# A change to a kernel

A Trainium2 kernel in raw Bass. Each change is traced through the code before it is run; then its result is given, and at the end why.

## The inputs

From the reference program:

~~~python
D_MODEL = 1024
BATCH = 1
SEQ = 256
DEPTH = 2
N_META = 16
Q_BLOCK = 128
N_BRANCH = 4
BRANCH_WIDTH = 512
A_HEADS = 4
A_HEAD_DIM = 64
A_V_DIM = 2 * A_HEAD_DIM
B_HEADS = 4
B_KEY_DIM = 64
B_VAL_DIM = 128
B_GATE_RANK = 16
B_GATE_TAU = 16.0
B_CHUNK = 64
C_HEADS = 4
C_Q_RANK = 256
C_KV_RANK = 128
C_NOPE_DIM = 128
C_ROPE_DIM = 64
C_V_DIM = 128
ROPE_THETA = 10000.0
D_Q_HEADS = 8
D_KV_HEADS = 2
D_HEAD_DIM = 64
WINDOW = 128
N_BUCKETS = 32
MAX_DISTANCE = 128
N_BIAS_COLS = 2 * A_HEADS + D_Q_HEADS
D_FF = 2816
CONV_WIDTH = 3
NORM_EPS = 1e-6
NEG_INF = -1e30
IN_WIDTHS = (
    A_HEADS * 2 * A_HEAD_DIM,
    A_HEADS * 2 * A_HEAD_DIM,
    A_HEADS * A_V_DIM,
    B_HEADS * B_KEY_DIM,
    B_HEADS * B_KEY_DIM,
    B_HEADS * B_VAL_DIM,
    B_HEADS * B_VAL_DIM,
    2 * B_GATE_RANK,
    C_Q_RANK,
    C_KV_RANK,
    C_ROPE_DIM,
    D_Q_HEADS * D_HEAD_DIM,
    D_KV_HEADS * D_HEAD_DIM,
    D_KV_HEADS * D_HEAD_DIM,
    N_BRANCH * D_MODEL,
)
HEAD_DIM = 64
def setup_inputs(seed=0):
    out = dict(first_inputs(seed))
    for name, value in second_inputs(seed + 1).items():
        if name != "x":
            out[name + "_2"] = value
    return out
def setup_inputs(seed=0):
    import zlib
    import numpy as np
    out = dict(_drawn_inputs(seed))
    spreads = {}
    factors = {'mla_q_norm': 7.054,
     'mla_kv_norm': 4.128,
     'swa_sinks': 8.0,
     'ffn1_norm_2': 8.0,
     'mix_norm_2': 4.497,
     'ffn2_norm_2': 8.0,
     'ret_gn_2': 8.0,
     'final_norm_2': 2.773}
    for name, (base, spread) in spreads.items():
        noise = np.random.default_rng([zlib.crc32(name.encode()), seed]).standard_normal(out[name].shape)
        drawn = base * np.exp(spread * noise) if base else spread * noise
        out[name] = jnp.asarray(drawn.astype(out[name].dtype))
    for name, factor in factors.items():
        out[name] = (out[name] * factor).astype(out[name].dtype)
    return out
~~~

## The kernel

This version passes the check below. Parts that the changes do not touch are left out, as marked.

~~~python
import math
import numpy as np
import concourse.bass as bass
from concourse import mybir
from contextlib import ExitStack
F32 = mybir.dt.float32
F32R = mybir.dt.float32r
ACT = mybir.ActivationFunctionType
ALU = mybir.AluOpType
AX = mybir.AxisListType
DM = 1024
T1 = 272
TP = 288
QT = 96
T2 = 256
DFF = 2816
NFF = DFF // 128
LB = 559
EPS = 1e-6
# ... lines 20 to 25 stand in the diff
_n = 0
for _k, _c in WIN_TILES.items():
    WIN_AT[_k] = _n
    _n += _c
NRAW, NSPL = 4, 3
# ... lines 31 to 60 left out
def constants():
    c0, c1, c2 = {}, {}, {}
# ... lines 63 to 65 left out
    c0["eps"] = np.tile(np.array([[EPS, GEPS, 1.0, 0.0]], np.float32), (128, 1))
# ... lines 67 to 121 left out
        self.count, self.value = count, value
class Instruction:
    def __init__(self, fn):
        self.fn, self.sem, self.by, self.mark = fn, None, 0, None
    def then_inc(self, count, by=1):
        assert self.sem is None
        count.value += by
        self.sem, self.by, self.mark = count.sem, by, Mark(count, count.value)
        return self.mark
    def emit(self, eng):
        i = self.fn(eng)
        if self.sem is not None:
            i.then_inc(self.sem, self.by)
# ... lines 135 to 140 stand in the diff
            top[m.count] = max(m.value, top.get(m.count, 0))
        for count, value in top.items():
            if self.seen.get(count, 0) < value:
                self.seen[count] = value
                self.items.append(Mark(count, value))
    def put(self, fn):
# ... lines 147 to 152 stand in the diff
    def matmul(self, *a, **k):
        return self.put(lambda e: e.matmul(*a, **k))
    def memset(self, *a, **k):
        return self.put(lambda e: e.memset(*a, **k))
    def reciprocal(self, *a, **k):
        return self.put(lambda e: e.reciprocal(*a, **k))
    def scalar_tensor_tensor(self, *a, **k):
        return self.put(lambda e: e.scalar_tensor_tensor(*a, **k))
# ... lines 161 to 164 left out
    def tensor_scalar(self, *a, **k):
        return self.put(lambda e: e.tensor_scalar(*a, **k))
    def tensor_tensor(self, *a, **k):
        return self.put(lambda e: e.tensor_tensor(*a, **k))
    def tensor_tensor_reduce(self, *a, **k):
        return self.put(lambda e: e.tensor_tensor_reduce(*a, **k))
    def tensor_tensor_scan(self, *a, **k):
        return self.put(lambda e: e.tensor_tensor_scan(*a, **k))
# ... lines 173 to 178 stand in the diff
            if isinstance(i, Instruction) and i.by < 16:
                return i.mark or i.then_inc(self.own)
        return None
# ... lines 182 to 187 left out
def flat(marks):
    out = []
    for m in marks:
        if isinstance(m, (list, tuple)):
# ... lines 192 to 195 left out
class Ring:
    def __init__(self, bufs):
        self.bufs, self.free, self.n = bufs, [[] for _ in bufs], 0
    def take(self):
        i = self.n % len(self.bufs)
        self.n += 1
        free = self.free[i]
        assert free is not None, "a buffer that was not given back"
        self.free[i] = None
        return i, self.bufs[i], free
    def give(self, i, *toks):
        self.free[i] = flat(toks)
class Core:
# ... lines 209 to 214 stand in the diff
        t = (ctx or self.ctx).enter_context(self.nc.sbuf_tensor(name, shape, dt))
        return t[tuple(slice(None) for _ in shape)]
    def count(self, name):
        if name not in self.counts:
            self.counts[name] = Count(self.ctx.enter_context(self.nc.semaphore("s_" + name)))
        return self.counts[name]
    def load(self, queue, count, dst, src):
        return queue.dma_start(dst, src).then_inc(count, 16)
    def weights_init(self):
        self.raw = [self.sb(f"raw{i}", [128, 1024]) for i in range(NRAW)]
        self.whi = [self.sb(f"whi{i}", [128, 1024], F32R) for i in range(NSPL)]
        self.wlo = [self.sb(f"wlo{i}", [128, 1024], F32R) for i in range(NSPL)]
        self.rawsem = [self.count(f"raw{i}") for i in range(NRAW)]
        self.n_dma = self.n_split = self.n_need = 0
        self.split_tok, self.dma_tok, self.used_tok = {}, {}, {}
    def w_dma(self, j):
        name, tile, k0, nk = self.order[j]
        src = self.io[name][tile][:, k0 * 128:(k0 + nk) * 128]
        dst = self.raw[j % NRAW][:, 0:nk * 128]
        free = self.split_tok.get(j - NRAW)
        self.SP.wait(free)
        self.dma_tok[j] = self.load(self.SP, self.rawsem[j % NRAW], dst, src)
    def w_split(self, j):
        nk = self.order[j][3]
        n = nk * 128
        raw, hi, lo = (b[:, 0:n] for b in (self.raw[j % NRAW], self.whi[j % NSPL], self.wlo[j % NSPL]))
        used = self.used_tok.get(j - NSPL)
        self.AC.wait(self.dma_tok[j], used)
        t1 = self.AC.activation(hi, raw, ACT.Copy).then_inc(self.count("w_split_ac"))
# ... lines 244 to 250 stand in the diff
        if self.order is None:
# ... lines 252 to 258 stand in the diff
            self.w_split(self.n_split)
            self.n_split += 1
        return self.whi[i % NSPL], self.wlo[i % NSPL], self.split_tok[i], i
# ... lines 262 to 267 stand in the diff
                wh, wl, ready, i = self.w_need((name, tile, k0, m))
                self.PE.wait(ready, free)
                for k in range(m):
                    self.PE.wait(x_after(k0 + k) if callable(x_after) else x_after)
                    a, b = wh[:, k * 128:(k + 1) * 128], wl[:, k * 128:(k + 1) * 128]
                    h, l = xh[:, k0 + k, :], xl[:, k0 + k, :]
                    begin, end = k0 + k == 0, k0 + k == nk - 1
                    self.PE.matmul(ps[:, 0:T], a, h, start=begin, stop=False)
                    self.PE.matmul(ps[:, 0:T], a, l, start=False, stop=False)
                    last = self.PE.matmul(ps[:, 0:T], b, h, start=False, stop=end)
                tok = last.then_inc(self.count("dense_pe"))
                self.used_tok[i] = tok
            out = evac(n, ps, tok)
# ... lines 281 to 286 stand in the diff
            eng = "ac" if self.flip else "dv"
        if eng == "ac":
            self.AC.wait(*after)
            return self.AC.activation(dst, src, ACT.Copy).then_inc(self.count("copy_ac"))
        if eng == "gp":
            self.GP.wait(*after)
            return self.GP.tensor_copy(dst, src).then_inc(self.count("copy_gp"))
        self.DV.wait(*after)
        return self.DV.tensor_copy(dst, src).then_inc(self.count("copy_dv"))
    def split(self, hi, lo, src, *after, scale=1.0):
        self.AC.wait(*after)
        t1 = self.AC.activation(hi, src, ACT.Copy, scale=scale).then_inc(self.count("split_ac"))
        if scale == 1.0:
            self.DV.wait(t1, *after)
            t2 = self.DV.tensor_tensor(lo, src, hi.bitcast(F32), ALU.subtract).then_inc(self.count("split_dv"))
        else:
            self.DV.wait(t1, *after)
            t2 = self.DV.scalar_tensor_tensor(lo, src, scale, hi.bitcast(F32), ALU.mult,
                                                          ALU.subtract).then_inc(self.count("split_dv"))
        return [t1, t2]
    def rstd(self, dst, ps, n, after, eps=0, use_ln=True):
# ... lines 308 to 310 left out
        t = self.AC.activation(dst, ps, ACT.Ln, bias=c, scale=1.0 / n).then_inc(self.count("rstd_ac"))
        self.AC.wait(t)
        t = self.AC.activation(dst, dst, ACT.Exp, scale=-0.5).then_inc(self.count("rstd_ac"))
        return t
    def sumsq(self, srcs, T, after, parts=128, w=None):
        slot, ps, free = self.dps.take()
        w = self.c0("ones") if w is None else w
        n = len(srcs)
        for k, s in enumerate(srcs):
            qi, sq, qf = self.sqr.take()
            o = sq[:, 0:T]
            self.AC.wait(qf, after[k] if isinstance(after, list) and len(after) == n else after)
            t = self.AC.activation(o, s, ACT.Square).then_inc(self.count("sumsq_ac"))
            self.PE.wait(t, free)
            last = self.PE.matmul(ps[:, 0:T], w, o, start=(k == 0), stop=(k == n - 1)).then_inc(self.count("sumsq_pe"))
            free = None
# ... lines 327 to 335 stand in the diff
            self.acc_tok = self.AC.activation(acc, src, ACT.Square).then_inc(self.count("sq_add_ac"))
            return
# ... lines 338 to 343 stand in the diff
    def rms(self, cols):
# ... lines 345 to 351 stand in the diff
        return t
    def c0(self, k):
        a, n = self.at0[k]
        return self.C0[:, a:a + n]
# ... lines 356 to 361 left out
    def gain(self, k, l):
        a, n, w = self.atg[k]
        return self.G[:, a + l * w:a + (l + 1) * w]
    def wide(self):
        S, f = self.sps.bufs[0], self.sps.take()[2]
        self.narrow_dps = self.dps
        self.dps = Ring(self.dps.bufs + [S[:, i, :] for i in range(3)])
        self.dps.free = self.narrow_dps.free + [f] * 3
    def narrow(self):
        free = self.dps.free
        self.dps = self.narrow_dps
        self.dps.free = free[:3]
        self.sps.give(0, free[3:])
    def norm_in(self, h, T, gname, l, after):
        r = self.rs[:, 0:T]
# ... lines 377 to 406 stand in the diff
        out = []
        for i, (a, n) in enumerate(cuts):
            slot, ps, free = self.tps.take()
            o = ps[0:n, 0:rows]
            self.PE.wait(free, after)
            t = self.PE.transpose(o, src[:, a:a + n], self.c0("ident")[0:rows, 0:rows]).then_inc(self.count("to_tokens_pe"))
            c = self.copy(dst(i), o, t)
# ... lines 414 to 416 left out
    def probs(self, P, pairs, bias, scale, sink, after, pfree):
        slot, S, free = self.sps.take()
        for t in range(3):
            for n, (q, k) in enumerate(pairs):
                self.PE.wait(free, after)
                last = self.PE.matmul(
                    S[0:QT, t, 0:T1], q[:, QT * t:QT * (t + 1)], k[:, 0:T1],
                    start=(n == 0), stop=(n == len(pairs) - 1))
        last = last.then_inc(self.count("probs_pe"))
        si, st, sf = self.stat.take()
        mx, nm, sm, es = (st[0:QT, a:a + 3] for a in (0, 4, 8, 12))
        if bias is None:
            self.DV.wait(last, sf)
            t0 = self.DV.tensor_reduce(mx, S[0:QT, :, 0:T1], AX.X, ALU.max).then_inc(self.count("probs_dv"))
            src = S[0:QT, :, 0:T1]
            bi = None
        else:
            bi, Sb, bf = self.ssb.take()
            for t in range(3):
                self.DV.wait(last, sf, bf)
# ... lines 437 to 441 left out
            src = Sb
# ... lines 443 to 446 left out
        t0 = self.DV.tensor_scalar(nm, mx, -scale, None, ALU.mult).then_inc(self.count("probs_dv"))
        for t in range(3):
            self.AC.wait(t0, pfree)
            te = self.AC.activation(P[:, t, :], src[:, t, :], ACT.Exp, bias=nm[:, t:t + 1],
                                                     scale=scale, accum_out=sm[:, t:t + 1])
# ... lines 452 to 456 left out
        if sink is not None:
            self.AC.wait(t0)
            te = self.AC.activation(es, nm, ACT.Exp, bias=sink).then_inc(self.count("probs_ac"))
        return sm, (es if sink is not None else None), te, si
    def weights_of(self, sm, es, te, mul=None):
        self.DV.wait(te)
        if es is not None:
            te = self.DV.tensor_tensor(sm, sm, es, ALU.add).then_inc(self.count("probs_dv"))
# ... lines 465 to 487 left out
        slot, ps, free = self.dps.take()
# ... lines 489 to 507 left out
        self.xh, self.xl = sb("xh", [128, 8, T1], F32R), sb("xl", [128, 8, T1], F32R)
        self.h = sb("h", [128, 8, T1])
        self.u8 = sb("u8", [128, 8, T1])
        self.rs = sb("rs", [128, T1])
        self.sqr = Ring([sb(f"sq{i}", [128, T1]) for i in range(3)])
        self.accr = Ring([sb(f"acc{i}", [128, T1]) for i in range(2)])
        self.tmp = Ring([sb(f"tmp{i}", [128, T1]) for i in range(4)])
        self.x_free = self.u8_free = self.rs_free = None
        pt = lambda n, s: self.ctx.enter_context(nc.psum_tensor(n, s, F32))[tuple(slice(None) for _ in s)]
        self.dps = Ring([pt(f"pd{i}", [128, 512]) for i in range(3)])
# ... lines 518 to 526 left out
        self.first = [self.const]
        self.s_c1 = self.count("c1")
        self.s_tab, self.s_bias, self.s_out = self.count("tab"), self.count("bias"), self.count("out")
    def bias_tables(self):
        B = self.R1[0:16, 0:2 * LB].rearrange("p (a b) -> p a b", a=2)
# ... lines 532 to 534 left out
        for a, n in ((0, 512), (512, LB - 512)):
            slot, ps, free = self.dps.take()
            self.PE.wait(c, self.first)
# ... lines 538 to 544 left out
        t = self.DV.tensor_tensor(B[:, 1, :], B[:, 1, :], W[0:16, 2, :], ALU.add).then_inc(self.count("bias_tables_dv"))
        for m in range(2):
            src = B[:, m, :].unsqueeze(1).to_broadcast([16, QT, LB])
            self.GP.wait(t)
            d = self.load(self.GP, self.s_tab, self.io["scr"][m], src)
        self.scr_ready = d
    def load_bias(self, dst, m, head0, c0, n, *after):
        scr = self.io["scr"]
        base = (m * 16 + head0) * QT * LB + 95 + c0
        src = bass.AP(tensor=scr.tensor, offset=base, ap=[[LB - 1, QT], [QT * LB, 8], [1, n]])
        self.GP.wait(self.scr_ready, after)
# ... lines 556 to 583 left out
    def evac_to(self, dst, scale, after):
        def f(n, ps, tok):
            d, s = dst(n), ps[:, 0:T1]
            self.flip ^= 1
            if self.flip:
                self.AC.wait(tok, after)
                return self.AC.activation(d, s, ACT.Copy, scale=scale).then_inc(self.count("evac_to_ac"))
            if scale == 1.0:
                self.DV.wait(tok, after)
                return self.DV.tensor_copy(d, s).then_inc(self.count("evac_to_dv"))
            self.DV.wait(tok, after)
            return self.DV.tensor_scalar(d, s, scale, None, ALU.mult).then_inc(self.count("evac_to_dv"))
        return f
    def evac_v(self, dst, cuts, after, outs):
        def f(n, ps, tok):
            ti, tb, tf = self.tmp.take()
            t = self.copy(tb[:, 0:T1], ps[:, 0:T1], tok, tf)
            o = self.to_tokens(tb, lambda i: dst(i, n), cuts, [t, after])
            self.tmp.give(ti, self.PE.mark())
            outs.extend(o)
            return t
# ... lines 605 to 622 left out
    def lam(self, l):
# ... lines 624 to 626 left out
        for i in range(2):
            ti, tb, tf = self.tmp.take()
            self.DV.wait(tf, self.first, self.fence())
            t = self.DV.tensor_tensor_reduce(
                tb[:, 0:64], L[:, 128 * i:128 * i + 64], L[:, 128 * i + 64:128 * i + 128], 1.0, 0.0,
                ALU.mult, ALU.add, v[:, i:i + 1]).then_inc(self.count("lam_dv"))
            self.tmp.give(ti, t)
        self.AC.wait(t)
        t = self.AC.activation(v[:, 2:4], v[:, 0:2], ACT.Exp).then_inc(self.count("lam_ac"))
        self.DV.wait(t)
        t = self.DV.tensor_tensor(v[:, 4:5], v[:, 3:4], v[:, 2:3], ALU.subtract).then_inc(self.count("lam_dv"))
        self.DV.wait(t)
        t = self.DV.tensor_scalar(v[:, 5:6], v[:, 4:5], -lam_init, None, ALU.add).then_inc(self.count("lam_dv"))
        self.lam_tok = t
    def a_attn(self, l):
# ... lines 642 to 647 left out
        self.P.free = own.free + [[self.u8_free], [self.u8_free]]
        turned = None
        for h in range(5):
# ... lines 651 to 669 left out
            if h < 4:
                (p0, P0, s0, t0, i0), (p1, P1, s1, t1, i1) = Ps
                t0 = self.weights_of(s0, None, t0)
                t1 = self.weights_of(s1, None, [t1, self.lam_tok], self.lamv[0:QT, 5:6])
                for t in range(3):
                    self.DV.wait(t0)
                    a = self.DV.tensor_scalar(P0[:, t, :], P0[:, t, :], s0[:, t:t + 1], None, ALU.mult).then_inc(self.count("a_attn_dv"))
                    self.DV.wait(a, t1, self.lam_tok)
# ... lines 678 to 684 left out
        own.free = self.P.free[:2]
        self.u8_free = flat([self.u8_free, self.P.free[2:]])
# ... lines 687 to 693 left out
    def head_norm(self, g, outs, scale, extra):
        rr = []
        self.AC.table(LNEXP)
        for h in range(4):
# ... lines 698 to 700 left out
            t = self.AC.activation(tb[:, 0:T1], ps[:, 0:T1], ACT.Ln,
                                                             bias=self.c0("eps")[:, 0:1], scale=1.0 / 128).then_inc(self.count("head_norm_ac"))
# ... lines 703 to 707 left out
        for h, (ti, tb, t) in enumerate(rr):
            self.AC.wait(t)
            t = self.AC.activation(tb[:, 0:T1], tb[:, 0:T1], ACT.Exp, scale=-0.5).then_inc(self.count("head_norm_ac"))
# ... lines 711 to 721 left out
    def b_in(self, l):
        f = self.r1_free
        Q, K, R, V, BG, QD, KI, KB, DEC, KT = self.carve(self.R1, [
# ... lines 725 to 731 left out
        def silu2(n, ps, tok):
            self.AC.wait(tok, f)
            t = self.AC.activation(R[:, n, :], ps[:, 0:T1], ACT.Tanh, scale=0.5).then_inc(self.count("b_in_ac"))
            self.DV.wait(t)
            return self.DV.scalar_tensor_tensor(R[:, n, :], R[:, n, :], 1.0, ps[:, 0:T1], ALU.add, ALU.mult).then_inc(self.count("b_in_dv"))
# ... lines 737 to 739 left out
    def b_attn(self, l):
        Q, K, R, V, BG, QD, KI, KB, DEC, KT = self.B
        LA, BB = KB[:, 0:4, :], KB[:, 4:8, :]
# ... lines 743 to 746 left out
        for c in range(4):
# ... lines 748 to 752 left out
            t = self.DV.tensor_scalar(QD[:, c, :], ps[:, 0:T1], GB[:, c:c + 1], None, ALU.add).then_inc(self.count("b_attn_dv"))
# ... lines 754 to 756 left out
        t = self.AC.activation(KI, QD, ACT.Abs).then_inc(self.count("b_attn_ac"))
        self.AC.wait(t)
        t = self.AC.activation(KI, KI, ACT.Exp, scale=-1.0).then_inc(self.count("b_attn_ac"))
        self.AC.wait(t)
        t = self.AC.activation(KI, KI, ACT.Ln, bias=one).then_inc(self.count("b_attn_ac"))
        self.DV.wait(t, self.r1_free)
        t = self.DV.scalar_tensor_tensor(LA, QD, 0.0, KI, ALU.min, ALU.subtract).then_inc(self.count("b_attn_dv"))
# ... lines 764 to 777 left out
        tq = self.AC.activation(QD, BB, ACT.Exp, scale=1.0 / 16).then_inc(self.count("b_attn_ac"))
        self.AC.wait(t0)
        tk = self.AC.activation(KI, BB, ACT.Exp, scale=-1.0 / 16).then_inc(self.count("b_attn_ac"))
        kr = []
        for g, (en0, en1) in enumerate(((15, 79), (0, 16))):
# ... lines 783 to 790 left out
            for c in range(2):
                self.DV.wait(t0)
                a = self.DV.tensor_tensor(
                    L2[:, c, 0:16], B2[:, c, 0:16], e0[:, c, :].to_broadcast([128, 16]), ALU.subtract).then_inc(self.count("b_attn_dv"))
                self.DV.wait(t0)
                b = self.DV.tensor_tensor(
                    L2[:, c, 16:T1].rearrange("p (n s) -> p n s", n=4),
                    B2[:, c, 16:T1].rearrange("p (n s) -> p n s", n=4),
                    e1[:, c, :].unsqueeze(2).to_broadcast([128, 4, 64]), ALU.subtract).then_inc(self.count("b_attn_dv"))
# ... lines 800 to 802 left out
        to = self.AC.activation(LA, LA, ACT.Exp, scale=-1.0 / 16).then_inc(self.count("b_attn_ac"))
        for g in range(2):
# ... lines 805 to 807 left out
            self.DV.wait(tq)
# ... lines 809 to 822 left out
        for d in range(2):
            order = list(range(5)) if d == 0 else list(range(4, -1, -1))
            prev = None
            for n in range(4):
# ... lines 827 to 836 left out
                for p in range(2):
                    c = 2 * d + p
                    for r in range(2):
                        rows = slice(64 * r, 64 * r + 64)
                        dst = ST[rows, d, n, p, :]
                        src = ps[rows, p * 256 + r * 128:p * 256 + (r + 1) * 128]
# ... lines 843 to 856 left out
        for ch, (a0, L) in enumerate(self.CCUT):
# ... lines 858 to 878 left out
            first, second = [], []
# ... lines 880 to 903 left out
    def rope(self, dst, x, T, cos, sin, rot, after, wdeps):
        slot, ps, free = self.dps.take()
        self.PE.wait(free, after, wdeps)
        t = self.PE.matmul(ps[:, 0:T], rot, x, start=True, stop=True).then_inc(self.count("rope_pe"))
        ti, tb, tf = self.tmp.take()
        self.DV.wait(t, tf, wdeps)
        a = self.DV.tensor_tensor(tb[:, 0:T], ps[:, 0:T], sin, ALU.mult).then_inc(self.count("rope_dv"))
# ... lines 911 to 914 left out
        c = self.DV.tensor_tensor(dst, dst, tb[:, 0:T], ALU.add).then_inc(self.count("rope_dv"))
        self.tmp.give(ti, c)
        return c
    def c_in(self, l):
# ... lines 919 to 932 left out
        for (a, b), g, dp in (((0, 2), self.gain("qn", l), q_in), ((2, 3), self.gain("kvn", l), kv_in)):
# ... lines 934 to 936 left out
            for i in range(a, b):
                self.DV.wait(t)
                t1 = self.DV.scalar_tensor_tensor(
# ... lines 940 to 1016 left out
    def d_attn(self, l):
# ... lines 1018 to 1021 left out
        for h in range(8):
            r = slice(64 * (h % 2), 64 * (h % 2) + 64)
            def evac(ps, tok, r=r, h=h):
                return self.copy(self.of[r, h // 2, :], ps[r, 0:T1], tok, self.of_free)
# ... lines 1026 to 1035 left out
    def merge(self, l, n):
        ready = self.o_ready
        for t in range(8):
# ... lines 1039 to 1046 left out
            def evac(_, ps, tok):
                if n == 0:
                    self.DV.wait(tok, tg, self.u8_free)
                    return self.DV.scalar_tensor_tensor(mg, tb, 1.0, ps[:, 0:T1], ALU.add, ALU.mult).then_inc(self.count("merge_dv"))
                self.DV.wait(tok, tg)
                a = self.DV.scalar_tensor_tensor(tb, tb, 1.0, ps[:, 0:T1], ALU.add, ALU.mult).then_inc(self.count("merge_dv"))
                self.GP.wait(a, self.mg_tok.get(t))
                b = self.GP.tensor_tensor(mg, mg, tb, ALU.add).then_inc(self.count("merge_gp"))
                self.mg_tok[t] = b
                return a
# ... lines 1057 to 1064 left out
    def run(self, *gens):
        live = [[g, k, 0] for g, k in gens]
        while live:
            it = min(live, key=lambda it: (it[2] + 1) / it[1])
# ... lines 1069 to 1074 left out
    def late(self, f, *a):
        yield from f(*a)
    def mixer(self, l):
        self.xdep_l = self.norm_in(self.h[:, :, :], T1, "mix_pre", l, self.h_tok)
# ... lines 1079 to 1084 stand in the diff
        run((late(self.b_attn, l), 1), (self.seq(late(self.merge, l, 0), late(self.c_in, l)), 1))
        run((late(self.c_attn, l), 1), (self.seq(late(self.merge, l, 1), late(self.d_in, l)), 2))
        run((late(self.d_attn, l), 3), (late(self.merge, l, 2), 2))
        run((late(self.merge, l, 3), 1))
        sp = []
# ... lines 1090 to 1109 stand in the diff
        def conv(tile, which):
            def f(_, ps, tok):
                ti, tb, tf = self.tmp.take()
                bufs[which] = (ti, tb)
                w = [cw[:, 3 * tile + i:3 * tile + i + 1] for i in range(3)]
                self.AC.wait(tok, tf)
                a = self.AC.activation(tb, ps[:, 0:T1], ACT.Identity, bias=cb[:, tile:tile + 1], scale=w[1]).then_inc(self.count("conv_ffn_ac"))
                self.DV.wait(a)
                b = self.DV.scalar_tensor_tensor(tb[:, 1:T1], ps[:, 0:T1 - 1], w[0], tb[:, 1:T1], ALU.mult, ALU.add).then_inc(self.count("conv_ffn_dv"))
                self.DV.wait(b)
                c = self.DV.scalar_tensor_tensor(tb[:, 0:T1 - 1], ps[:, 1:T1], w[2], tb[:, 0:T1 - 1], ALU.mult, ALU.add).then_inc(self.count("conv_ffn_dv"))
                return c
            return f
        def product(tile, which):
# ... lines 1124 to 1130 left out
        def give_act(j, m):
            s = self.split(self.ah[:, j, 0:T1], self.al[:, j, 0:T1], m[1], m[2], self.a_free)
# ... lines 1133 to 1135 left out
        for j in range(NFF):
# ... lines 1137 to 1139 left out
            v = product(NFF + j, 1)
            self.AC.wait(g[2])
            tg = self.AC.activation(g[1], g[1], ACT.Gelu_apprx_tanh).then_inc(self.count("conv_ffn_ac"))
            if m:
                give_act(j - 1, m)
# ... lines 1145 to 1160 stand in the diff
        self.wide()
# ... lines 1162 to 1167 stand in the diff
            self.tmp.give(m[0], s)
            acts.append(s)
        m = None
        for j in range(NFF):
# ... lines 1172 to 1176 left out
            def up(_, ps, tok):
# ... lines 1178 to 1184 left out
            self.run((self.dense(f"{which}_in{l}", [NFF + j], (xh, xl), 8, T2, up, lambda k: xd[k]), 1))
            m = ti, tb, self.evacuated
        give_act(NFF - 1, m)
        self.x_free = self.PE.mark()
        self.residual(f"{which}_out{l}", (self.ah[:, :, 0:T2], self.al[:, :, 0:T2]), NFF, 0.5, lambda k: acts[k])
        self.a_free = self.PE.mark()
        self.narrow()
    def residual(self, name, x, nk, scale, x_after):
        H = self.h[:, :, 16:T1]
        out = []
        def evac(n, ps, tok):
# ... lines 1196 to 1202 stand in the diff
        self.h_tok = out
    def second_alloc(self, ctx):
        sb = lambda n, s, d=F32: self.sb(n, s, d, ctx)
# ... lines 1206 to 1211 left out
    def take_in(self, name, tiles, evac, xd):
        return self.dense(name, tiles, (self.xh[:, :, 0:T2], self.xl[:, :, 0:T2]), 8, T2, evac, lambda k: xd[k])
    def evac2(self, dst, scale, after):
        def f(n, ps, tok):
            d, s = dst(n), ps[:, 0:T2]
            self.flip ^= 1
            if self.flip:
                self.AC.wait(tok, after)
                return self.AC.activation(d, s, ACT.Copy, scale=scale).then_inc(self.count("evac2_ac"))
            self.DV.wait(tok, after)
            return self.DV.tensor_scalar(d, s, scale, None, ALU.mult).then_inc(self.count("evac2_dv"))
        return f
    def evac_v2(self, V, outs, after):
        def f(n, ps, tok):
            ti, tb, tf = self.tmp.take()
            t = self.copy(tb[:, 0:T2], ps[:, 0:T2], tok, tf)
            outs.extend(self.to_tokens(tb, lambda i: V[:, i, n * 128:(n + 1) * 128], self.KCUT, [t, after]))
            self.tmp.give(ti, self.PE.mark())
            return t
        return f
    def roped(self, dst, cos, sin, rot, scale, outs, after):
        def f(n, ps, tok):
            ti, tb, tf = self.tmp.take()
            self.AC.wait(tok, tf)
            t = self.AC.activation(tb[:, 0:T2], ps[:, 0:T2], ACT.Copy, scale=scale).then_inc(self.count("roped_ac"))
            c = self.rope(dst[:, n, :], tb[:, 0:T2], T2, cos, sin, rot, t, after)
            self.tmp.give(ti, c)
            outs.append(c)
            return t
# ... lines 1241 to 1247 left out
    def scores2(self, K, Q, h, S, free, ready):
        r = slice(64 * (h % 2), 64 * (h % 2) + 64)
        q, k = Q[r, h // 2, :], K[r, h // 2, :]
        self.PE.wait(free, ready)
        self.PE.matmul(S[:, 0:128], q[:, 0:128], k[:, 0:128], start=True, stop=True)
        return self.PE.matmul(S[:, 128:384], q[:, 128:256], k, start=True, stop=True).then_inc(self.count("scores2_pe"))
    def turn2(self, P, dep):
        slot, ps, free = self.tps.take()
        I = self.c0("ident")
# ... lines 1257 to 1261 left out
        c = self.copy(pt, ps[:, 0:384], t, bf)
        self.tps.give(slot, c)
        return bi, pt, c, t
    def hybrid(self, l):
# ... lines 1266 to 1268 left out
        xd = self.norm_in(self.h[:, :, 16:T1], T2, "mix_norm", l, self.h_tok)
        RQ, RK, RV, RG, DQ, DK, DV_, O = self.carve(self.M, [(4, T2), (4, T2), (2, 512), (4, T2), (4, T2), (4, T2), (2, 512), (8, T2)])
        c2 = self.c2
        outs, outd = [self.c2_ready], []
        cr = (c2("cosr"), c2("sinr"), self.c0("rot"))
# ... lines 1274 to 1279 stand in the diff
                outs = [self.c2_ready]
                yield from self.take_in(nm, [p], self.roped(RQ[:, p:p + 1, :], *cr, 1.0, outs, m0), xd)
                yield from self.take_in(nm, [4 + p], self.roped(RK[:, p:p + 1, :], *cr, 0.125, outs, m0), xd)
                yield from self.take_in(nm, [8 + p], self.evac_v2(RV[:, :, p * 128:(p + 1) * 128], outs, m0), xd)
                def silu2(n, ps, tok, p=p, outs=outs):
                    self.AC.wait(tok, m0)
                    t = self.AC.activation(RG[:, p, :], ps[:, 0:T2], ACT.Tanh, scale=0.5).then_inc(self.count("hybrid_ac"))
                    self.DV.wait(t)
                    t = self.DV.scalar_tensor_tensor(RG[:, p, :], RG[:, p, :], 1.0, ps[:, 0:T2], ALU.add, ALU.mult).then_inc(self.count("hybrid_dv"))
                    outs.append(t)
                    return t
                yield from self.take_in(nm, [12 + p], silu2, xd)
# ... lines 1292 to 1301 left out
        done, sp = [], {}
# ... lines 1303 to 1306 left out
        def retention():
            for pr in range(4):
# ... lines 1309 to 1337 left out
                d = self.DV.tensor_tensor(o, o, ps[:, 0:T2], ALU.subtract).then_inc(self.count("hybrid_dv"))
# ... lines 1339 to 1354 left out
        def dilated():
            for h in range(9):
                if h:
# ... lines 1358 to 1364 left out
                    last = bi, Sb, t
                if h < 8:
# ... lines 1367 to 1375 left out
                    t = self.DV.tensor_tensor_reduce(
                        Sb[:, 128:384], S[:, 128:384], lnc[:, 256:512], 1.0, -3e38, ALU.add, ALU.max, st[:, 1:2]).then_inc(self.count("hybrid_dv"))
# ... lines 1378 to 1382 left out
                    t = self.AC.activation(Sb[:, 128:384], Sb[:, 128:384], ACT.Exp, bias=st[:, 3:4], accum_out=st[:, 5:6]).then_inc(self.count("hybrid_ac"))
# ... lines 1384 to 1405 left out
        self.residual("hyb_out", (self.xh[:, :, 0:T2], self.xl[:, :, 0:T2]), 8, 1.0, lambda k: sp[k])
        self.x_free = self.PE.mark()
    def stick(self, l):
        m0 = self.fence()
        for ring in (self.wb, self.wc, self.wd, self.stat2, self.s2, self.o2):
            ring.free = [m0 for _ in ring.free]
        xd = self.norm_in(self.h[:, :, 16:T1], T2, "mix_norm", l, self.h_tok)
        Q, K, V, O = self.carve(self.M, [(8, T2), (8, T2), (2, 1024), (8, T2)])
# ... lines 1414 to 1419 stand in the diff
                def keep(f, outs=outs):
                    def g(n, ps, tok):
                        t = f(n, ps, tok)
# ... lines 1423 to 1425 left out
                yield from self.take_in("sb_in", [p], keep(self.evac2(lambda n, p=p: Q[:, p, :], 0.125, m0)), xd)
                yield from self.take_in("sb_in", [8 + p], keep(self.evac2(lambda n, p=p: K[:, p, :], 1.0, m0)), xd)
                yield from self.take_in("sb_in", [16 + p], self.evac_v2(V[:, :, p * 128:(p + 1) * 128], outs, m0), xd)
                if p == 7:
                    self.projected = self.PE.mark()
                ready[p] = outs
# ... lines 1432 to 1434 left out
        def heads():
            one_, two = {}, {}
            for h in range(18):
                if h < 16:
# ... lines 1439 to 1441 left out
                    Z = S[:, 0:384]
# ... lines 1443 to 1447 left out
                    t1 = self.AC.activation(A[:, :], Z, ACT.Abs).then_inc(self.count("stick_ac"))
                    self.AC.wait(t1)
                    t1 = self.AC.activation(A[:, :], A[:, :], ACT.Exp, scale=-1.0).then_inc(self.count("stick_ac"))
                    self.AC.wait(t1)
                    t1 = self.AC.activation(A[:, :], A[:, :], ACT.Ln, bias=one).then_inc(self.count("stick_ac"))
                    one_[h] = (slot, Z, bi, A, t1)
                if 0 < h < 17:
                    (bi, A, ci, R, t3) = two[h - 1]
                    self.AC.wait(t3)
                    t4 = self.AC.activation(A[:, :], R[:, :], ACT.Exp).then_inc(self.count("stick_ac"))
                    self.wc.give(ci, t4)
                    two[h - 1] = (bi, A, t4)
                if h < 16:
                    slot, Z, bi, A, t1 = one_.pop(h)
                    ci, R, cf = self.wc.take()
                    self.DV.wait(t1)
                    t1 = self.DV.scalar_tensor_tensor(A[:, :], Z, 0.0, A[:, :], ALU.max, ALU.add).then_inc(self.count("stick_dv"))
                    for a, n, b in ((0, 128, 0), (128, 256, 256)):
                        self.DV.wait(t1, cf)
                        t2 = self.DV.tensor_tensor_scan(
                            R[:, a:a + n][:, ::-1], A[:, a:a + n][:, ::-1], mk[:, b:b + n][:, ::-1], 0.0, ALU.add, ALU.mult)
                    t2 = t2.then_inc(self.count("stick_dv"))
                    self.DV.wait(t2)
                    t2 = self.DV.tensor_tensor(R[:, :], Z, R[:, :], ALU.subtract).then_inc(self.count("stick_dv"))
                    self.s2.give(slot, t2)
                    self.GP.wait(t2)
                    self.GP.tensor_tensor(R[:, 0:128], R[:, 0:128], ng[:, 0:128], ALU.add)
                    self.GP.wait(t2)
                    t3 = self.GP.tensor_tensor(R[:, 128:384], R[:, 128:384], ng[:, 256:512], ALU.add).then_inc(self.count("stick_gp"))
# ... lines 1477 to 1496 left out
        done, sp = [], []
        self.run((heads(), 1), (project(), 1))
        self.residual("sb_out", (self.xh[:, :, 0:T2], self.xl[:, :, 0:T2]), 8, 1.0, lambda k: sp[k])
        self.x_free = self.PE.mark()
    def final(self):
        H = self.h[:, :, 16:T1]
# ... lines 1503 to 1505 left out
        for k in range(8):
            u = self.u8[:, k, 0:T2]
            self.DV.wait(t, self.u8_free)
            t1 = self.DV.scalar_tensor_tensor(u, H[:, k, :], g[:, k:k + 1], r, ALU.mult, ALU.mult).then_inc(self.count("final_dv"))
            self.SP.wait(t1)
            stored = self.load(self.SP, self.s_out, self.io["out"][k], u)
        self.SP.wait(stored)
    def build(self):
        with ExitStack() as ctx:
            self.ctx = ctx
            self.PE, self.DV, self.AC, self.GP, self.SP = (
                Queue(self.count("last_" + n)) for n in ("pe", "dv", "ac", "gp", "sp"))
            self.consts = constants()
            self.setup()
            self.r0_free = self.r1_free = self.a_free = None
# ... lines 1521 to 1527 stand in the diff
                self.first_alloc(c)
            self.bias_tables()
            self.r1_free = [self.scr_ready]
            with ExitStack() as c:
                self.C2 = self.sb("C2", [128, self.n2], ctx=c)
                with ExitStack() as d:
                    self.ah, self.al = (self.sb(n, [128, NFF, T1], F32R, d) for n in ("ah", "al"))
                with ExitStack() as d:
                    self.second_alloc(d)
            for l in range(2):
                if st > 2 * l:
# ... lines 1539 to 1543 left out
                    self.GP.wait(self.r0_free)
# ... lines 1545 to 1550 left out
            if st > 4:
                f = self.fence()
                self.a_free = f
                self.GP.wait(f)
                self.c2_ready = self.load(self.GP, self.s_tab, self.C2[:, :], self.io["c2"])
                self.swiglu("ffn1", 0)
                S = self.sps.bufs[0]
# ... lines 1558 to 1589 left out
def tiles(w):
# ... lines 1591 to 1637 left out
def lay_out(inp):
    a = {}
    cols = win_columns()
# ... lines 1641 to 1643 left out
        a[f"w_in{l}"] = tiles(inp["w_in"][l][:, cols])
# ... lines 1645 to 1654 left out
    a["sb_in"], a["sb_out"] = tiles(inp["sb_w_in_2"][0]), tiles(inp["sb_w_out_2"][0])
# ... lines 1656 to 1659 left out
    c0, c1, c2 = constants()
# ... lines 1661 to 1664 left out
def kernel(stage=99, **inputs):
# ... lines 1666 to 1670 left out
    for n_pass in range(2):
        nc = bacc.Bacc("TRN2", target_bir_lowering=False, num_devices=1)
        io = {k: nc.dram_tensor("in_" + k, v.shape, F32, kind="ExternalInput").ap() for k, v in arrays.items()}
        io["scr"] = nc.dram_tensor("scr", (2, 16, QT, LB), F32, kind="Internal").ap()
        io["out"] = nc.dram_tensor("out", (8, 128, T2), F32, kind="ExternalOutput").ap()
# ... lines 1676 to 1682 left out
~~~

## The check

Each version is built for the chip and then run in the instruction-level simulator with its race detector on. The run must end, and the outputs must be finite and agree with the reference within bounds. A version can fail by a data race, a semaphore race, a deadlock, NaN or inf, wrong values, a read of memory that it has not written, or a refusal by the build. The simulator fills memory that was never written with NaN and refuses most reads of bytes that still belong to an earlier tile. The race detector takes semaphore waits and drains, with what follows from them, as order. Queue order serves between TensorE's matmuls and transposes, except in the row-tile case below; on another engine it does not order a compute instruction's write after an earlier compute instruction's read, whatever the distance. It also counts as data races, when nothing orders them, two engines on one PSUM bank and 32-partition quadrant, reads included; two matmuls from different row tiles of one tiling mode into one bank and quadrant; and two Pool instructions in which different Q7 cores both read or both write the same 16 partitions, the cores being counted from each operand's start partition. A wait on an engine's compute instruction covers its earlier compute instructions. Most reads of SBUF or PSUM bytes last written under another tensor's name are refused, padding included.

## Change 1, to the kernel above

~~~diff
--- before.py
+++ after.py
@@ -20,6 +20,7 @@
 GEPS = 1e-5
 BIG = 1e30
 LNEXP = "natural_log_exp_and_others"
+IN_LNEXP = (ACT.Ln, ACT.Exp, ACT.Copy, ACT.Identity, ACT.Square, ACT.Abs)
 WIN_TILES = {"a_q": 4, "a_k": 4, "a_v": 4, "b_q": 2, "b_k": 2, "b_v": 4, "b_r": 4, "b_g": 1,
              "c_qa": 2, "c_kva": 1, "c_kr": 1, "d_q": 4, "d_k": 2, "d_v": 1, "gate": 32}
 WIN_AT = {}
@@ -135,6 +136,7 @@
 class Queue:
     def __init__(self, own):
         self.own, self.items, self.seen = own, [], {}
+        self.loaded = None
     def wait(self, *marks):
         top = {}
         for m in flat(marks):
@@ -147,6 +149,8 @@
         self.items.append(Instruction(fn))
         return self.items[-1]
     def activation(self, *a, **k):
+        if a[2] not in IN_LNEXP:
+            self.loaded = None
         return self.put(lambda e: e.activation(*a, **k))
     def dma_start(self, *a, **k):
         return self.put(lambda e: e.dma_start(*a, **k))
@@ -173,6 +177,9 @@
     def transpose(self, *a, **k):
         return self.put(lambda e: e.transpose(*a, **k))
     def table(self, name):
+        if self.loaded == name:
+            return
+        self.loaded = name
         self.put(lambda e: e.preload_act_table_set(name))
     def mark(self):
         for i in reversed(self.items):
@@ -209,6 +216,7 @@
     def __init__(self, nc, io, order, stage=99):
         self.nc, self.io, self.order, self.stage = nc, io, order, stage
         self.asked = []
+        self.led = {}
         self.counts = {}
         self.flip = 0
     def sb(self, name, shape, dt=F32, ctx=None):
@@ -244,7 +252,7 @@
         self.DV.wait(self.dma_tok[j], t1, used)
         t2 = self.DV.tensor_tensor(lo, raw, hi.bitcast(F32), ALU.subtract).then_inc(self.count("w_split_dv"))
         self.split_tok[j] = [t1, t2]
-    def w_need(self, key):
+    def w_need(self, key, further=True):
         i = self.n_need
         self.n_need += 1
         self.asked.append(key)
@@ -252,7 +260,7 @@
             return self.whi[0], self.wlo[0], None, i
         assert self.order[i] == key, (self.order[i], key)
         n = len(self.order)
-        while self.n_split < min(n, i + NSPL):
+        while further and self.n_split < min(n, i + NSPL):
             while self.n_dma < min(n, self.n_split + NRAW):
                 self.w_dma(self.n_dma)
                 self.n_dma += 1
@@ -262,6 +270,13 @@
     def dense(self, name, tiles, x, nk, T, evac, x_after):
         xh, xl = x
         for n, tile in enumerate(tiles):
+            if (name, tile) in self.led:
+                slot, ps, tok = self.led.pop((name, tile))
+                out = evac(n, ps, tok)
+                self.dps.give(slot, out)
+                self.evacuated = out
+                yield
+                continue
             slot, ps, free = self.dps.take()
             for k0 in range(0, nk, 8):
                 m = min(8, nk - k0)
@@ -281,6 +296,26 @@
             self.dps.give(slot, out)
             self.evacuated = out
             yield
+    def lead(self, name, tiles, x, nk, T, x_after):
+        xh, xl = x
+        part = []
+        for n, tile in enumerate(tiles):
+            slot, ps, free = self.dps.take()
+            wh, wl, ready, i = self.w_need((name, tile, 0, nk), further=(n == 0))
+            self.PE.wait(ready, free)
+            part.append([tile, slot, ps, wh, wl, i])
+        for k in range(nk):
+            self.PE.wait(x_after(k))
+            for p in part:
+                tile, slot, ps, wh, wl, i = p
+                a, b = wh[:, k * 128:(k + 1) * 128], wl[:, k * 128:(k + 1) * 128]
+                self.PE.matmul(ps[:, 0:T], a, xh[:, k, :], start=(k == 0), stop=False)
+                self.PE.matmul(ps[:, 0:T], a, xl[:, k, :], start=False, stop=False)
+                last = self.PE.matmul(ps[:, 0:T], b, xh[:, k, :], start=False, stop=(k == nk - 1))
+                if k == nk - 1:
+                    tok = last.then_inc(self.count("dense_pe"))
+                    self.used_tok[i] = tok
+                    self.led[name, tile] = slot, ps, tok
     def copy(self, dst, src, *after, eng=None):
         if eng is None:
             self.flip ^= 1
@@ -327,9 +362,10 @@
             self.sqr.give(qi, last)
         return slot, ps, last
     def sq_begin(self):
+        self.AC.table(LNEXP)
         self.acc_i, self.acc, self.acc_free = self.accr.take()
-        self.acc_tok = None
-    def sq_add(self, src, cols, after):
+        self.acc_tok = self.sq_last = None
+    def sq_add(self, src, cols, after, last=False):
         acc = self.acc[:, cols]
         if self.acc_tok is None:
             self.AC.wait(after, self.acc_free)
@@ -338,6 +374,9 @@
         qi, sq, qf = self.sqr.take()
         self.AC.wait(qf, after)
         t = self.AC.activation(sq[:, cols], src, ACT.Square).then_inc(self.count("sq_add_ac"))
+        if last:
+            self.sq_last = qi, sq, t
+            return
         self.GP.wait(t, self.acc_tok)
         self.acc_tok = self.GP.tensor_tensor(acc, acc, sq[:, cols], ALU.add).then_inc(self.count("sq_add_gp"))
         self.sqr.give(qi, self.acc_tok)
@@ -345,7 +384,11 @@
         slot, ps, free = self.dps.take()
         T = cols.stop - cols.start
         self.PE.wait(free, self.acc_tok)
-        t = self.PE.matmul(ps[:, 0:T], self.c0("ones"), self.acc[:, cols], start=True, stop=True).then_inc(self.count("rms_pe"))
+        self.PE.matmul(ps[:, 0:T], self.c0("ones"), self.acc[:, cols], start=True, stop=False)
+        qi, sq, tq = self.sq_last
+        self.PE.wait(tq)
+        t = self.PE.matmul(ps[:, 0:T], self.c0("ones"), sq[:, cols], start=False, stop=True).then_inc(self.count("rms_pe"))
+        self.sqr.give(qi, t)
         self.accr.give(self.acc_i, t)
         t = self.rstd(self.rs[:, 0:T], ps[:, 0:T], DM, [t, self.rs_free])
         self.dps.give(slot, t)
@@ -377,30 +420,54 @@
         t = self.rms(slice(T1 - T, T1))
         g = self.gain(gname, l)
         out = []
-        for k in range(8):
-            u = self.u8[:, k, 0:T]
-            hh, ll = self.xh[:, k, 0:T], self.xl[:, k, 0:T]
-            self.DV.wait(t, self.x_free, self.u8_free)
-            t1 = self.DV.scalar_tensor_tensor(u, h[:, k, :], g[:, k:k + 1], r,
-                                                                    ALU.mult, ALU.mult).then_inc(self.count("norm_in_dv"))
-            out.append(self.split(hh, ll, u, t1))
-        self.u8_free = out[-1]
+        self.DV.wait(t, self.x_free, self.u8_free)
+        self.AC.wait(self.x_free)
+        self.GP.wait(self.x_free)
+        for k in range(9):
+            if k < 8:
+                u = self.u8[:, k, 0:T]
+                t1 = self.DV.scalar_tensor_tensor(u, h[:, k, :], g[:, k:k + 1], r,
+                                                  ALU.mult, ALU.mult).then_inc(self.count("norm_in_dv"))
+                self.AC.wait(t1)
+                t2 = self.AC.activation(self.xh[:, k, 0:T], u, ACT.Copy).then_inc(self.count("norm_in_ac"))
+            if k:
+                p = k - 1
+                lo, up, hi = self.xl[:, p, 0:T], self.u8[:, p, 0:T], self.xh[:, p, 0:T].bitcast(F32)
+                if p % 2:
+                    self.GP.wait(was)
+                    t3 = self.GP.tensor_tensor(lo, up, hi, ALU.subtract).then_inc(self.count("norm_in_gp"))
+                else:
+                    self.DV.wait(was)
+                    t3 = self.DV.tensor_tensor(lo, up, hi, ALU.subtract).then_inc(self.count("norm_in_dv"))
+                out.append([was, t3])
+            was = t2
+        self.u8_free = out[-2:]
         self.rs_free = t1
         return out
-    def norm_add(self, h, y, T, gname, l, after):
+    def evac_y(self, gname, l, n_last, after):
+        g = self.gain(gname, l)
+        def f(n, ps, tok):
+            d, s = self.u8[:, n, :], ps[:, 0:T1]
+            self.sq_add(s, slice(0, T1), tok, last=(n == n_last))
+            self.DV.wait(tok, after)
+            y = self.DV.tensor_scalar(d, s, g[:, n:n + 1], None, ALU.mult).then_inc(self.count("evac_y_dv"))
+            return [y, self.AC.mark()]
+        return f
+    def norm_add(self, h, y, T):
         r = self.rs[:, 0:T]
         t = self.rms(slice(0, T))
-        g = self.gain(gname, l)
         out = []
         self.sq_begin()
-        for k in range(8):
-            self.DV.wait(t)
-            t1 = self.DV.scalar_tensor_tensor(y[:, k, 0:T], y[:, k, 0:T], g[:, k:k + 1], r,
-                                                               ALU.mult, ALU.mult).then_inc(self.count("norm_add_dv"))
-            self.DV.wait(t1)
-            t2 = self.DV.tensor_tensor(h[:, k, :], h[:, k, :], y[:, k, 0:T], ALU.add).then_inc(self.count("norm_add_dv"))
-            out.append(t2)
-            self.sq_add(h[:, k, :], slice(0, T1), t2)
+        self.DV.wait(t)
+        for k in range(9):
+            if k < 8:
+                t1 = self.DV.tensor_tensor(y[:, k, 0:T], y[:, k, 0:T], r, ALU.mult).then_inc(self.count("norm_add_dv"))
+            if k:
+                self.DV.wait(was)
+                t2 = self.DV.tensor_tensor(h[:, k - 1, :], h[:, k - 1, :], y[:, k - 1, 0:T], ALU.add).then_inc(self.count("norm_add_dv"))
+                out.append(t2)
+                self.sq_add(h[:, k - 1, :], slice(0, T1), t2, last=(k == 8))
+            was = t1
         self.rs_free = t1
         return out
     def to_tokens(self, src, dst, cuts, after, rows=128):
@@ -1079,6 +1146,7 @@
         self.x_after = lambda k: self.xdep_l[k]
         self.mg_tok = {}
         self.merges = 0
+        self.lead(f"w_in{l}", [WIN_AT["a_q"], WIN_AT["a_q"] + 1], (self.xh, self.xl), 8, T1, self.x_after)
         run, late = self.run, self.late
         run((late(self.a_in, l), 1))
         run((late(self.a_attn, l), 1), (late(self.b_in, l), 1))
@@ -1090,20 +1158,16 @@
         free = self.PE.mark()
         for k in range(8):
             sp.append(self.split(self.xh[:, k, :], self.xl[:, k, :], self.u8[:, k, :], free, self.mg_tok[k], scale=0.5))
-        ys = []
-        def evac(n, ps, tok):
-            y = self.copy(self.u8[:, n, :], ps[:, 0:T1], tok, sp)
-            ys.append(y)
-            self.sq_add(self.u8[:, n, :], slice(0, T1), y)
-            return y
+        evac = self.evac_y("mix_post", l, 7, sp)
         self.sq_begin()
         run((self.dense(f"w_out{l}", range(8), (self.xh, self.xl), 8, T1, evac, lambda k: sp[k]), 1))
         self.x_free = self.PE.mark()
-        self.h_tok = self.norm_add(self.h[:, :, :], self.u8, T1, "mix_post", l, list(ys))
+        self.h_tok = self.norm_add(self.h[:, :, :], self.u8, T1)
         self.u8_free = self.DV.mark()
     def conv_ffn(self, l):
         self.wide()
         xd = self.norm_in(self.h[:, :, :], T1, "ffn_pre", l, self.h_tok)
+        self.lead(f"ffn_up{l}", [0, NFF], (self.xh, self.xl), 8, T1, lambda k: xd[k])
         cw, cb = self.gain("conv_w", l), self.gain("conv_b", l)
         bufs = {}
         acts = []
@@ -1145,16 +1209,11 @@
             pair = g + (tg,), v
         give_act(NFF - 1, times(*pair))
         self.x_free = self.PE.mark()
-        ys = []
-        def evac(n, ps, tok):
-            y = self.copy(self.u8[:, n, :], ps[:, 0:T1], tok, self.u8_free)
-            ys.append(y)
-            self.sq_add(self.u8[:, n, :], slice(0, T1), y)
-            return y
+        evac = self.evac_y("ffn_post", l, 7, self.u8_free)
         self.sq_begin()
         self.run((self.dense(f"ffn_down{l}", range(8), (self.ah, self.al), NFF, T1, evac, lambda k: acts[k]), 1))
         self.a_free = self.PE.mark()
-        self.h_tok = self.norm_add(self.h[:, :, :], self.u8, T1, "ffn_post", l, list(ys))
+        self.h_tok = self.norm_add(self.h[:, :, :], self.u8, T1)
         self.u8_free = self.DV.mark()
         self.narrow()
     def swiglu(self, which, l):
@@ -1162,6 +1221,7 @@
         H = self.h[:, :, 16:T1]
         xh, xl = self.xh[:, :, 0:T2], self.xl[:, :, 0:T2]
         xd = self.norm_in(H, T2, f"{which}_norm", l, self.h_tok)
+        self.lead(f"{which}_in{l}", [0, NFF], (xh, xl), 8, T2, lambda k: xd[k])
         acts = []
         def give_act(j, m):
             s = self.split(self.ah[:, j, 0:T2], self.al[:, j, 0:T2], m[1][:, 0:T2], m[2], self.a_free)
@@ -1196,7 +1256,7 @@
             self.DV.wait(tok)
             t = self.DV.scalar_tensor_tensor(H[:, n, :], ps[:, 0:T2], scale, H[:, n, :], ALU.mult, ALU.add).then_inc(self.count("residual_dv"))
             out.append(t)
-            self.sq_add(H[:, n, :], slice(16, T1), t)
+            self.sq_add(H[:, n, :], slice(16, T1), t, last=(n == 7))
             return t
         self.sq_begin()
         self.run((self.dense(name, range(8), x, nk, T2, evac, x_after), 1))
@@ -1274,6 +1334,7 @@
         cd = (c2("cosd"), c2("sind"), c2("rotd"))
         m0 = m0 + [self.c2_ready]
         nm = "hyb_in"
+        self.lead(nm, [0, 4], (self.xh[:, :, 0:T2], self.xl[:, :, 0:T2]), 8, T2, lambda k: xd[k])
         ret_ready, dil_ready = {}, {}
         def project():
             for p in range(4):
@@ -1414,6 +1475,7 @@
         one = self.c0("eps")[:, 2:3]
         mk, ng = self.c2("smask"), self.c2("snm")
         ready = {}
+        self.lead("sb_in", [0, 8], (self.xh[:, :, 0:T2], self.xl[:, :, 0:T2]), 8, T2, lambda k: xd[k])
         def project():
             for p in range(8):
                 outs = []
@@ -1521,7 +1583,7 @@
             self.h_tok = self.first
             self.sq_begin()
             for k in range(8):
-                self.sq_add(self.h[:, k, :], slice(0, T1), self.first)
+                self.sq_add(self.h[:, k, :], slice(0, T1), self.first, last=(k == 7))
             st = self.stage
             fin = None
             with ExitStack() as c:
~~~

### Trace

**Step 1. Hunks in order.**
- `IN_LNEXP`, `Queue.loaded`, `activation`, `table`: repeated table preloads are skipped.
- `self.led`, `w_need(further)`, `dense`, `lead`: two tiles are computed ahead and keep two `dps` slots, two `whi`/`wlo` slots and `used_tok` entries.
- `sq_begin`, `sq_add(last)`, `rms`: the last square stays in an `sqr` slot and goes through a second ones-matmul, bypassing the GP add.
- `norm_in`: pipelined by one trip; odd `xl` subtractions move to GP; `u8_free` becomes two pairs.
- `evac_y`: new evacuation, ACT square and DVE gain, both from PSUM `ps`.
- `norm_add`: drops the gain and pipelines the two DVE operations.
- Calls: `lead` in mixer, conv_ffn, swiglu, hybrid and stick; `evac_y` in mixer and conv_ffn; `last=` in residual and build.

**Step 2. Tables.** Can a skipped load leave the wrong set? A function outside `IN_LNEXP`, such as Tanh or Gelu, executes `self.loaded = None` when queued, so the next `table(LNEXP)` emits a load. Queue order equals emission order, and every member of the tuple is either an ln/exp function or a filler one. A redundant load would cost only time. Closed.

**Step 3. `w_need(further=False)`.** Let the lead begin at i=0. The first call splits j=0,1,2. The second, i=1, splits nothing, and slot 1 is ready from the first call. `lead` sets `used_tok[0]` and `used_tok[1]` at k=7. The next dense, i=2, splits 3 and 4, which look up `used_tok.get(0)` and `get(1)`, both present. At a middle i=m, the first call splits up to m+2, which needs `used_tok[m-1]`, set by the preceding dense. The matmuls for m and m+1 read slots m%3 and (m+1)%3, distinct. Letting the second call split j=m+3 would have missed `used_tok[m]`, and the flag prevents that. Closed by `while further and ...`.

**Step 4. PSUM slots held by `lead`.** Narrow `dps` has 3 slots. In hybrid, the lead holds a and b; the led evacuation of tile 0 calls `roped`, whose `rope` takes c. Then a is given back, and tile 4's `rope` takes a while b is still held. No slot is taken before it is given. Tiles 0 and 4 match `[p]`, `[4 + p]` at p=0; stick's 0 and 8 match too. Swiglu and conv_ffn run wide, with six slots. The two groups lie in separate `[128, 512]` fp32 tensors of 2 KiB each, so `start` flags do not disturb one another. The body of `a_in` is left out; its order of tiles cannot be checked from the print.

**Step 5. `rms` with two matmuls.** The first matmul, start=True, reads `acc` after `acc_tok`; the second waits `tq` and reads `sq[:, cols]`. Columns: `norm_add` writes 0:272 and `norm_in` reads 0:272 or 16:272; residual writes 16:272 and the next reads 16:272. All bytes are written. `acc` holds squares 0 to 6 and `sq` holds 7, so the sum is complete. One of 3 `sqr` slots is retained from the last add to `rms`, and nothing printed takes three others meanwhile. Closed.

**Step 6. `norm_in`.** Trip k=0: DVE writes u8[0], ACT waits t1 and writes xh[0], `was`=t2. k=1: the same for tile 1, then p=0 on DVE after `was`, which follows t1 transitively. k=2: p=1 on GP after ACT's token for tile 1. k=8: only p=7, on GP. Who protects old `xh`/`xl` readers? `self.DV.wait(t, self.x_free, self.u8_free)`, `self.AC.wait(self.x_free)` and `self.GP.wait(self.x_free)` do. Both GP inputs are SBUF. `out[-2:]` holds DVE's p=6 and GP's p=7 along with ACT tokens, so every last reader of u8 is covered. Does DVE have the h it reads? The square of h[7] waits its t2, `rms` waits that square, and DVE waits `rms`. Sound.

**Step 7. `norm_add` reading `y`.** The old square read u8, so `rms` implied that y was written. The new one reads PSUM; what orders DVE's y writes before DVE's read? After 8 tiles in the mixer, `rms` takes the `dps` slot that tile 5 gave back with `[y5, AC mark]`. `PE.wait(free, ...)` makes t follow y5, which covers y0 to y5. In conv_ffn, wide, the slot is tile 2's, covering y0 to y2. Trips k=0 and 1 read y0 and y1: covered. From k=1, `self.DV.wait(was)` waits for a later DVE instruction than y7, and so covers y7 before trip 2. That suspicion does not hold up.

**Step 8. Algebra of `norm_add`.** The old form was y·g·r with r from the ungained y. The new form squares `s` from PSUM without gain, stores s·g, then multiplies by `r`. The values are equal up to rounding.

**Step 9. `evac_y` on the PSUM bank.** Tile n=0: PE finishes with `tok`. `self.sq_add(s, slice(0, T1), tok, last=(n == n_last))` finds `acc_tok` None, so `self.AC.wait(after, self.acc_free)` precedes a Square reading `ps[:, 0:272]`. Next comes `self.DV.wait(tok, after)` and `self.DV.tensor_scalar(d, s, ...)`, reading the same `ps[:, 0:272]`. `after` is `sp`, the splits made before the projection. Neither list contains ACT's square of this tile.

Could a different wait order them? For n=3, ACT waits `qf` and `tok`, where `qf` is a GP add over an older square; DVE waits `tok` and `sp`. DVE never waits for ACT's square n, and ACT never waits for DVE's y n. For n=7, `last=True` only drops the GP add. `self.AC.mark()` in the returned list protects the slot against the next PE write, not ACT against DVE. In the full printed path, `silu2` and `conv` place `self.DV.wait(t)` or `self.DV.wait(a)` between ACT and DVE on one bank; `evac_y` has no such line.

Both reads cover 128 partitions, all four quadrants, of one 2 KiB bank. The Trainium skill's PSUM page says that ScalarE-read with VectorE-read on one bank and quadrant collides, reads included. Both become ready at the same `tok`. The removed `self.copy(...)` followed by a square of u8 had kept ACT's square off the bank.

**Step 10. Remaining: conv_ffn.** The same function is used with `self.u8_free`, so the same unordered pair occurs for eight more tiles per layer. Residual squares SBUF H after DVE's token, so no pair arises there.

**Step 11. Weighing.** No earlier build refusal, missing token or deadlock appears in the printed lines. The unordered ACT and DVE accesses to one PSUM bank occur for every tile of `w_out0`, independent of values. The forecast is a data race through a PSUM bank conflict in `evac_y`, first met in the mixer's output projection of layer 0.

Verdict before the run: it fails with a data race (chance of passing: 4 in 100).

### Result

The version failed with a data race.

~~~text
PsumBankConflict: PSUM bank conflict (core 0): DVE READ(pd1) and the earlier Activation READ(pd1) both use PSUM bank 1, partitions 0-31, and nothing orders them: the earlier instruction is Activation instruction #376 and engine DVE is only synchronized with Activation instructions through #375.
Prior Instruction I-27359 : ACT Activation wait:S[s_dense_pe]>=115 out=[dt.float32@acc1_set:[[272, 128], [1, 272]]] in=[dt.float32@pd1_set:[[512, 128], [1, 272]], 0, 1, 0] func=ActivationFunctionType.Square  update:S[s_sq_add_ac]++1
Current Instruction I-21483 : DVE TensorScalarPtr wait:S[s_split_dv]>=27 out=[dt.float32@u8_set:[[2176, 128], [1, 272]]] in=[dt.float32@pd1_set:[[512, 128], [1, 272]], dt.float32@G_set+16:[[2062, 128], [1, 1]]] op0=AluOpType.mult reverse0=False op1=AluOpType.bypass reverse1=False apply_transpose=False is_tensor_scalar_addr=False is_scalar_tensor_tensor=False is_tensor_tensor_scan=False negate_second_output=False  update:S[s_evac_y_dv]++1
~~~

## Trying a fix

Step 9 found this fault: ACT #376, the `Square` of `pd1` into `acc1`, and DVE's multiply of `pd1` into `u8` meet in PSUM bank 1, while DVE knows ACT only through #375. `evac_y` must make DVE wait for that square; the one function serves both callers.

~~~diff
--- before.py
+++ after.py
@@ -450,5 +450,5 @@
             d, s = self.u8[:, n, :], ps[:, 0:T1]
             self.sq_add(s, slice(0, T1), tok, last=(n == n_last))
-            self.DV.wait(tok, after)
+            self.DV.wait(tok, after, self.AC.mark())
             y = self.DV.tensor_scalar(d, s, g[:, n:n + 1], None, ALU.mult).then_inc(self.count("evac_y_dv"))
             return [y, self.AC.mark()]
~~~

After `sq_add` the last ACT instruction is the square that reads `ps`, on all three of its paths, so `self.AC.mark()` names it and adds no increment. DVE then reads the bank only after ACT. The square waits for PE, older GP adds and the freed accumulator, never for this tile's DVE result, so no cycle arises. The main risk is a later fault that this one hid, in `lead`, the `norm_in` pipeline or left-out lines. Chance of passing: 84 in 100.

The patched version passed the check.

The run confirms that with DVE behind the square, `evac_y` has no unordered pair of readers, and that nothing else in the version fails the check; the patched version was not run on a chip. The patch cures the fault. It gives up the overlap of the square and the multiply of one tile, and keeps the rest of the change. No other printed place needs it. `lead` and the other hunks were not tested alone.

## Why change 1 failed

The deciding rule is that accesses by two engines to one PSUM bank and quadrant conflict when nothing orders them, reads included. The Trainium skill's PSUM page states it and measured ScalarE-read with VectorE-read as raising `PSUM_COLLISION` and mostly returning wrong data, so a chip would be harmed too wherever the two reads overlap in time (not run). Before the change, `copy` was the sole reader of the PSUM slice, and the Square read `u8`.

The trace in hindsight. The forecast was right, and step 9 decided it with the reported cause.

Step 9's "`qf` is a GP add over an older square" for n=3 is unsupported. With three `sqr` slots and n=0 taking none, the first slot reused within the projection is at n=4, and the earlier user at n=3 is not printed.

Step 11's place fits the message. `WIN_TILES` sums to 68. With 8 output tiles, 44 up tiles and the three increments of one down tile, whose 22 blocks run in three chunks, that makes at least 123, so `s_dense_pe` at 115 is before the token of the layer 0 FFN's first down tile.

Step 4 left `a_in` open. Its separate tensors hold in the wide ring too: `rms` takes the first slot of the new ring, so `lead` takes `pd1` and `pd2`. The patched version's pass settles the open point for the check, and agrees with steps 2 to 8. It includes step 7, because the patched version still writes `y` on DVE and reads it there in `norm_add`. None of this is shown for a chip.

To carry over. When a change makes a second engine read or write a PSUM bank and quadrant that another engine uses, check that waits, direct or through other engines, order the two accesses, two reads included. Sharing the matmul's token alone leaves its two readers unordered. A mark handed to the slot's next writer does not order them.
